# A change to a kernel

A Trainium2 kernel in raw Bass. Each change is traced through the code before it is run; then its result is given, and at the end why.

## The inputs

From the reference program:

~~~python
D_MODEL = 1024
BATCH = 1
SEQ = 512
DEPTH = 2
N_META = 16
D_MIX = D_MODEL
LRU_WIDTH = D_MIX // 2
LRU_HEADS = 8
LRU_HEAD_DIM = LRU_WIDTH // LRU_HEADS
CONV_WIDTH = 4
LRU_C = 8.0
MLA_HEADS = 8
QK_NOPE = 64
QK_ROPE = 32
V_DIM = (D_MIX - LRU_WIDTH) // MLA_HEADS
Q_LORA = 3 * D_MODEL // 8
KV_LORA = D_MODEL // 4
IN_COLS = 2 * LRU_WIDTH + Q_LORA + KV_LORA + QK_ROPE
D_FF = 11 * D_MODEL // 4
ROPE_THETA = 10000.0
Q_BLOCK = 128
EPS = 1e-6
kernel_name = 'hymba_rglru_mla_macaron_sandwich'
~~~

The reference program's inputs, by name, type and shape:

~~~text
x: float32 [1, 512, 1024]
meta_tokens: float32 [16, 1024]
ffn1_pre_g: float32 [2, 1024]
ffn1_w_gate: float32 [2, 1024, 2816]
ffn1_w_up: float32 [2, 1024, 2816]
ffn1_w_down: float32 [2, 2816, 1024]
ffn1_post_g: float32 [2, 1024]
mix_pre_g: float32 [2, 1024]
w_in: float32 [2, 1024, 1696]
lru_conv_w: float32 [2, 4, 512]
lru_conv_b: float32 [2, 512]
lru_w_a: float32 [2, 8, 64, 64]
lru_b_a: float32 [2, 512]
lru_w_x: float32 [2, 8, 64, 64]
lru_b_x: float32 [2, 512]
lru_lambda: float32 [2, 512]
mla_q_norm_g: float32 [2, 384]
mla_w_uq: float32 [2, 384, 768]
mla_kv_norm_g: float32 [2, 256]
mla_w_ukv: float32 [2, 256, 1024]
lru_out_g: float32 [2, 512]
mla_out_g: float32 [2, 512]
w_out: float32 [2, 1024, 1024]
mix_post_g: float32 [2, 1024]
ffn2_pre_g: float32 [2, 1024]
ffn2_w_gate: float32 [2, 1024, 2816]
ffn2_w_up: float32 [2, 1024, 2816]
ffn2_w_down: float32 [2, 2816, 1024]
ffn2_post_g: float32 [2, 1024]
~~~

## The kernel

This version passes the check below. Parts that the changes do not touch are left out, as marked.

~~~python
from contextlib import ExitStack
import numpy as np
import concourse.bass as bass
from concourse import mybir
F32 = mybir.dt.float32
F32R = mybir.dt.float32r
BF16 = mybir.dt.bfloat16
ALU = mybir.AluOpType
ACT = mybir.ActivationFunctionType
AX = mybir.AxisListType
P = 128
EPS = 1e-6
# ... lines 13 to 15 left out
T = N_META + SEQ
HALF = T // 2
D = 1024
DC = D // P
CONV = 4
W = 512
# ... lines 22 to 27 left out
QC = QL // P
KVL = 256
KVC = KVL // P
ROPE_THETA = 10000.0
RING = 4
# ... lines 33 to 46 left out
S_XR, S_CQ, S_GATE, S_CKV, S_KR, S_GR, S_K, S_Q, S_V, S_OUT = 0, 4, 7, 8, 10, 11, 15, 16, 20, 21
MIX_TILES = [DC] * 7 + [2 * WC] + [DC] * 7 + [4 * KVC] + [2 * QC] * 4 + [KVC * 4] + [DC] * DC
# ... lines 49 to 52 left out
FIRST = DC // 2 * P
# ... lines 54 to 56 left out
ACT_ORDER = {
# ... lines 58 to 61 left out
    DC: {(0, 0): [("out", 0)], (0, 1): [("hi", 0)], (0, 2): [("out", 1)], (0, 3): [("hi", 1)], (0, 4): [("out", 2)],
         (0, 5): [("hi", 2)], (0, 6): [("out", 3)], (0, 7): [("hi", 3)],
         (0, 8): [("out", 4), ("out", 5), ("out", 6), ("out", 7)], (1, 4): [("pre", 0)]},
}
POOL_ORDER = {0: {(0, 1): (0,), (0, 3): (1,), (0, 6): (2,), (1, 3): (3,)},
              2: {(0, 3): (0,), (0, 4): (1,), (0, 7): (2,), (1, 1): (3,)},
# ... lines 68 to 85 stand in the diff
    n = 0
# ... lines 87 to 97 stand in the diff
        PAIR_OF[u], NTH[u] = p, taken[p]
        taken[p] += 1
    cycle, turn = (0, 1, 2, 3), 0
    for b in range(NB):
# ... lines 102 to 114 left out
    ARENA = {slot0[b] + S_OUT + m: m - RING for b in range(1, NB, 3) for m in range(RING, DC)}
    PLACE, PREV = {}, {}
# ... lines 117 to 125 left out
    def pair_of(u):
        return PAIR_OF[u]
    def free_for(u):
        return NTH[u] + 1
    def read_out(u):
# ... lines 131 to 138 stand in the diff
        halved = [DC - lead - max(DC - k, lead) for k in split]
        n = sum(w + 2 * k for w, k in zip(whole[:b], halved[:b])) + m + 1 - lead
        return n if m - lead < whole[b] else n + s * halved[b]
    def sq_n(b, m, s=1):
        return events(b, m, s, 0)
# ... lines 144 to 150 stand in the diff
        return 2 * DC * b + DC * s + k + 1
    def hsum_n(b, s, k):
        return 2 * (DC - 1) * b + (DC - 1) * s + k
    with ExitStack() as ctx:
        def sem(name):
            return ctx.enter_context(nc.semaphore(name))
        base = [(nc.sbuf_base + 31) // 32 * 32]
        def sb_at(name, offset, shape, dt):
            return nc.alloc_sbuf_tensor_at(name, shape, dt, offset=offset)
# ... lines 160 to 166 left out
        CH = T * 4
        h = sb("h", [P, DC, T], F32)
        xh_at = base[0]
        xh = sb("xh", [P, DC, T], F32R)
        xl_at = base[0]
        xl = sb("xl", [P, DC, T], F32R)
        tail_step = sb_at("tail_step", xh_at, [P, DC, T], F32)
        f_ffn = sb_at("f_ffn", xl_at, [P, DC, T], F32)
        raw = sb("raw", [P, RING, MAXT * P], F32)
# ... lines 176 to 184 left out
        rs_in = sb("rs_in", [P, T], F32)
        tmp = [sb(f"tmp{i}", [P, T], F32) for i in range(5)]
        small = sb("small", [P, 64], F32)
# ... lines 188 to 193 stand in the diff
            if at is None:
                size = 4
                for s in shape[1:]:
# ... lines 197 to 236 left out
        def w_hi(n):
            return w_mix[ARENA[n]][:, 0, :] if n in ARENA else whi[:, PLACE[n], :]
        def w_lo(n):
            return w_mix[ARENA[n]][:, 1, :] if n in ARENA else wlo[:, PLACE[n], :]
# ... lines 241 to 258 left out
        def col(name, l, k, p=P):
            c = PCOL[name] + k
            return par[0:p, l, c:c + 1]
        def toks(t2, trim):
            return t2[:, N_META:T] if trim else t2[:, 0:T]
        def span(trim, s):
            return (N_META + s * (SEQ // 2), SEQ // 2) if trim else (s * HALF, HALF)
        def half(t2, trim, s):
            t0, nt = span(trim, s)
            return t2[:, t0:t0 + nt]
# ... lines 269 to 276 left out
        def bank(u, trim, s):
            c0 = pair_of(u) * 1024 + s * 512
            return ps[:, c0:c0 + span(trim, s)[1]]
# ... lines 280 to 286 left out
        def halves(t2, trim):
            return toks(t2, trim).rearrange("p (a b) -> p a b", a=2)
        def unit(u, trim, wide=False):
            if wide:
                return pair(pair_of(u))[:, 0:SEQ].rearrange("p (a b) -> p a b", a=2)
            return pair(pair_of(u)).rearrange("p (a b) -> p a b", a=2)[:, :, 0:span(trim, 0)[1]]
        def groups(trim, wide=False):
# ... lines 294 to 303 left out
        first_lo = sem("first_lo")
        rope0_in = sem("rope0_in")
        rope1_in = sem("rope1_in")
# ... lines 307 to 312 stand in the diff
        dve_chain = sem("dve_chain")
        setup_done = sem("setup_done")
        setup_exp = sem("setup_exp")
# ... lines 316 to 329 left out
        silu_ready = sem("silu_ready")
        hid_ready = sem("hid_ready")
        hidh_ready = sem("hidh_ready")
# ... lines 333 to 387 left out
        class Chain:
            def __init__(self, eng, s):
                self.eng, self.s, self.n = eng, s, 0
            def link(self, ins):
                self.n += 1
                ins.then_inc(self.s, 1)
                self.eng.wait_ge(self.s, self.n)
        NQ = 4
# ... lines 396 to 411 left out
        def score_cols(e):
            c0, nk = place(e), keys_of(e % NQ + 1)
            if e % NQ < NQ - 1:
                return ps[:, c0:c0 + nk]
            return ps[:, c0:c0 + 1024].rearrange("p (a b) -> p a b", a=2)[:, :, 0:HALF]
        def turned_cols(e):
# ... lines 418 to 423 stand in the diff
            return l
# ... lines 425 to 432 stand in the diff
                def tokens(i):
                    s, k0, nk = H_PARTS[i]
                    sp.dma_start(h[:, k0:k0 + nk, s * HALF:(s + 1) * HALF],
                                 a["x"][k0:k0 + nk, :, s * HALF:(s + 1) * HALF].rearrange("k p t -> p k t"))\
                        .then_inc(h_in[i], 16)
                g, u = a["ffn1_gate"][0], a["ffn1_up"][0]
                sp.dma_start(raw[:, 0, 0:FIRST], g[0, :, 0:FIRST]).then_inc(first_in, 16)
                tokens(0)
                sp.dma_start(raw[:, 0, FIRST:DC * P], g[0, :, FIRST:DC * P]).then_inc(raw_full[0], 16)
# ... lines 442 to 446 left out
                sp.dma_start(consts[:, :], a["consts"]).then_inc(consts_in, 16)
            for b in range(NB):
                l, s0 = b // 3, slot0[b]
                if b % 3 == 1:
                    for n in range(S_OUT):
                        if n < S_GATE:
                            src = a["w_in"][l, n]
                        elif n == S_GATE:
                            src = a["w_gates"][l]
                        elif n < S_K:
                            src = a["w_in"][l, n - 1]
                        elif n == S_K:
                            src = a["w_k"][l]
                        elif n < S_V:
                            src = a["w_q"][l, n - S_Q]
                        else:
                            src = a["w_v"][l]
                        load(s0 + n, src)
                        if n == RING:
                            sp.wait_ge(slots_used, slot_used(s0 - 1))
                            sp.dma_start(ropet[1][:, :], a["rope"][1]).then_inc(rope1_in, 16)
# ... lines 468 to 488 stand in the diff
                        sp.wait_ge(h_ready, seam_n(NB - 1, s, k))
                    elif k in POOL_TAIL:
                        sp.wait_ge(pool_tail, POOL_TAIL.index(k) + 1)
                    else:
                        sp.wait_ge(dve_tail, DVE_TAIL.index(k) + 1)
                    sp.dma_start(out[k][:, s * (SEQ // 2):(s + 1) * (SEQ // 2)], half(h[:, k, :], True, s))\
                        .then_inc(out_done, 16)
# ... lines 496 to 524 stand in the diff
                for s in range(2):
                    hs = half(tmp[4], trim, s)
                    for k in range(1, DC):
                        for q in order.get((s, k), ()):
                            lo(slot0[b] + q)
                        pool.wait_ge(hsq_ready, seam_n(b, s, k))
                        if k > 1:
                            pool.wait_ge(hsum_ready, hsum_n(b, s, k - 1))
                        nc.gpsimd.tensor_tensor(hs, hs, square_of(k, s, trim), ALU.add)\
# ... lines 534 to 544 stand in the diff
                nc.gpsimd.tensor_tensor(hk, hk, half(tail_step[:, k, :], True, 1), ALU.add).then_inc(pool_tail, 1)
        @block.scalar
        def _(act):
            chain = Chain(act, act_chain)
            act.dma_start(par[:, :, :], a["params"]).then_inc(par_in, 16)
# ... lines 550 to 561 stand in the diff
                                     bias=eps).then_inc(psum_free[pair_of(u)], 1)
                act.wait_ge(psum_free[pair_of(u)], read_out(u))
                return nc.scalar.activation(toks(dst, trim), toks(dst, trim), ACT.Exp, scale=-0.5, bias=bias)
            def rms_ln_half(dst, u, n, trim, s):
                return nc.scalar.activation(half(dst, trim, s), bank(u, trim, s), ACT.Ln, scale=1.0 / n,
# ... lines 567 to 574 left out
            def high_half(b, k, s, l, trim, g):
# ... lines 576 to 581 left out
                nc.scalar.activation(half(xh[:, k, :], trim, s), half(h[:, k, :], trim, s), ACT.Copy,
                                     scale=col(g, l, k)).then_inc(xh_ready, 1)
# ... lines 584 to 602 left out
            def output_chunk(b, m):
# ... lines 604 to 609 left out
                nc.scalar.activation(halves(f(b, m), trim), unit(u, trim, trim), ACT.Copy,
                                     scale=post_gain(b, m)).then_inc(psum_free[pair_of(u)], 1)
            def output_half(b, m, s):
# ... lines 613 to 621 left out
                ins = nc.scalar.activation(half(f(b, m), trim, s), out_bank(b, m, s), ACT.Copy,
                                           scale=post_gain(b, m))
# ... lines 624 to 631 left out
            def seam(b):
                first = DC - split[b - 1] if b else DC
                order = ACT_ORDER[0 if b == 0 else split[b - 1]]
                def at(s, k):
# ... lines 636 to 657 left out
            def first_seam():
                def first_high(q):
                    if q == 0:
                        act.wait_ge(first_in, 16)
                    else:
                        act.wait_ge(raw_full[0], 16)
                    at = slice(q * FIRST, (q + 1) * FIRST)
                    nc.scalar.activation(whi[:, 0, at], raw[:, 0, at], ACT.Copy)\
                        .then_inc(hi_ready if q else first_hi, 1)
# ... lines 667 to 690 left out
            act.wait_ge(setup_done, 1)
            nc.scalar.activation(small[:, 0:depth * WC], small[:, 0:depth * WC], ACT.Exp,
                                 scale=-1.0).then_inc(setup_exp, 1)
# ... lines 694 to 718 stand in the diff
                    output_chunk(b, m)
                    hi(out_slot(b, m) + RING)
            def mixer(b):
                l, s0 = b // 3, slot0[b]
                hi(s0 + 5)
                for c in range(WC):
                    act.wait_ge(xc_ready, WC * l + c + 1)
                    nc.scalar.activation(xch[:, c, :], xc[:, c, :], ACT.Copy).then_inc(xch_ready, 1)
# ... lines 727 to 729 left out
                for g, dst in enumerate((rg, ig)):
                    for c in range(WC):
# ... lines 732 to 734 left out
                        else:
                            act.wait_ge(slots_used, slot_used(s0 + S_GATE))
                        nc.scalar.activation(halves(dst[:, c, :], False), unit(u, False), ACT.Tanh,
                                             scale=0.5, bias=half_b[:, l, g, c:c + 1])\
                            .then_inc(psum_free[pair_of(u)], 1)
                    hi(s0 + 10 + g)
                for c in range(QC):
                    u = U[b, "cq"] + c
                    act.wait_ge(psum_free[pair_of(u)], read_out(u))
                    nc.scalar.activation(cqh[:, c, :], cq[:, c, :], ACT.Copy,
                                         scale=col("mla_q_norm_g", l, c)).then_inc(cqh_ready, 1)
                for c in range(WC):
                    u = U[b, "gate"] + c
                    A, nA = decay[:, 0, l, c:c + 1], decay[:, 1, l, c:c + 1]
                    act.wait_ge(psum_free[pair_of(u)], read_out(u))
# ... lines 750 to 761 left out
                for c in range(KVC):
                    act.wait_ge(ckvn_ready, KVC * l + c + 1)
                    nc.scalar.activation(ckvh[:, c, :], ckv[:, c, :], ACT.Copy,
                                         scale=col("mla_kv_norm_g", l, c)).then_inc(ckvh_ready, 1)
# ... lines 766 to 897 left out
        def _(dve):
# ... lines 899 to 912 left out
            def decay_rates():
                chain.link(nc.vector.tensor_scalar(sm(1), sm(1), 0.0, None, ALU.max))
                dve.wait_ge(setup_exp, 1)
                chain.link(nc.vector.tensor_scalar(sm(2), sm(0), 2.0, None, ALU.add))
                chain.link(nc.vector.reciprocal(sm(2), sm(2)))
                chain.link(nc.vector.tensor_tensor(sm(2), sm(0), sm(2), ALU.mult))
                chain.link(nc.vector.tensor_tensor(sm(3), sm(2), sm(2), ALU.mult))
                terms = [1.0 / (2 * i + 1) for i in range(9)]
                chain.link(nc.vector.tensor_scalar(sm(0), sm(3), terms[8], terms[7], ALU.mult, ALU.add))
                for i in range(6, -1, -1):
                    chain.link(nc.vector.tensor_tensor(sm(0), sm(0), sm(3), ALU.mult))
                    chain.link(nc.vector.tensor_scalar(sm(0), sm(0), terms[i], None, ALU.add))
                chain.link(nc.vector.tensor_tensor(sm(0), sm(0), sm(2), ALU.mult))
                chain.link(nc.vector.scalar_tensor_tensor(sm(0), sm(0), 2.0, sm(1), ALU.mult, ALU.add))
                nc.vector.tensor_scalar(decay[:, 0, :, :], sm(0), -LRU_C / 2, None, ALU.mult)
                nc.vector.tensor_scalar(decay[:, 1, :, :], sm(0), LRU_C / 2, None, ALU.mult)\
                    .then_inc(sp_ready, 1)
                dve.wait_ge(consts_in, 16)
                nc.vector.tensor_copy(identb[:, :], ident)
                nc.vector.tensor_copy(maskb[:, :], consts[:, C_MASK:C_MASK + P])
            def seam(b):
# ... lines 934 to 946 left out
                def operand_lo(k, s):
                    dve.wait_ge(xh_ready, seam_n(b, s, k))
                    nc.vector.scalar_tensor_tensor(half(xl[:, k, :], trim, s), half(h[:, k, :], trim, s),
                                                   col(g, l, k), half(xh[:, k, :], trim, s).bitcast(F32),
                                                   ALU.mult, ALU.subtract).then_inc(xl_ready, 1)
                def tail():
                    for k in range(DC + 1):
                        if k < DC:
                            nc.vector.tensor_tensor(half(tail_step[:, k, :], trim, 1), half(f(b - 1, k), trim, 1),
                                                    bank(U[b, "post"], trim, 1), ALU.mult).then_inc(step_ready, 1)
# ... lines 957 to 978 left out
            def first_seam():
                def low(n, part):
                    at = slice(0, DC * P) if part is None else slice(part * FIRST, (part + 1) * FIRST)
                    if part == 0:
                        dve.wait_ge(first_hi, 1)
# ... lines 984 to 990 stand in the diff
                                                   col("ffn1_pre_g", 0, k), half(xh[:, k, :], False, s).bitcast(F32),
                                                   ALU.mult, ALU.subtract).then_inc(xl_ready, 1)
                def add(k, s):
# ... lines 994 to 997 left out
                    nc.vector.tensor_tensor(hs, hs, square_of(k, s, False), ALU.add).then_inc(hsum_ready, 1)
# ... lines 999 to 1016 left out
            def add_square(b, m, s=None):
                trim = trimmed(b)
                part = toks if s is None else lambda t2, trim: half(t2, trim, s)
# ... lines 1020 to 1024 left out
                nc.vector.tensor_tensor(acc, acc, part(tmp[m % 2], trim), ALU.add).then_inc(sum_ready, 1)
            def output_sum(b):
                for m in range(1, DC - split[b]):
                    add_square(b, m)
                for m in range(max(DC - split[b], 1), DC - 1):
                    add_square(b, m, 0)
# ... lines 1031 to 1061 stand in the diff
                nc.vector.tensor_tensor(halves(dst, False), unit(u, False), halves(rs_in, False),
                                        ALU.mult).then_inc(psum_free[pair_of(u)], 1)
                dve.wait_ge(psum_free[pair_of(u)], read_out(u))
            def mixer(b):
                l, s0 = b // 3, slot0[b]
                dve.wait_ge(rs_pre, 2 * (b + 1))
                dve.wait_ge(slots_used, slot_used(s0))
                nc.vector.memset(xr[:, :, 0:CONV - 1], 0.0)
                for c in range(WC):
# ... lines 1071 to 1075 left out
                    for k in range(CONV - 1):
                        ins = nc.vector.scalar_tensor_tensor(x, xr[:, c, k:k + T], col(cw, l, k * WC + c), x,
# ... lines 1078 to 1082 left out
                for c in range(WC):
                    dve.wait_ge(xch_ready, WC * l + c + 1)
                    nc.vector.tensor_tensor(xcl[:, c, :], xc[:, c, :], xch[:, c, :].bitcast(F32),
                                            ALU.subtract).then_inc(xcl_ready, 1)
# ... lines 1087 to 1090 left out
                for c in range(QC):
                    dve.wait_ge(cqh_ready, QC * l + c + 1)
                    nc.vector.scalar_tensor_tensor(cql[:, c, :], cq[:, c, :], col("mla_q_norm_g", l, c),
                                                   cqh[:, c, :].bitcast(F32), ALU.mult,
                                                   ALU.subtract).then_inc(cql_ready, 1)
# ... lines 1096 to 1198 left out
                def head_out(hd):
                    H = HEADS * l + hd
# ... lines 1201 to 1248 left out
                for c in range(WC):
# ... lines 1250 to 1256 left out
                    nc.vector.scalar_tensor_tensor(xl[:, WC + c, N_META:T], pr[:, 0:SEQ], g,
                                                   xh[:, WC + c, N_META:T].bitcast(F32), ALU.mult,
                                                   ALU.subtract).then_inc(psum_free[pair_of(u)], 1)
                output_sum(b)
            def square_sum(b, name, z, nch, n0, acc, done):
                for c in range(nch):
# ... lines 1263 to 1266 left out
                    else:
                        chain.link(nc.vector.tensor_tensor(tmp[4][:, :], z[:, c, :], z[:, c, :], ALU.mult))
                        ins = nc.vector.tensor_tensor(acc[:, :], acc[:, :], tmp[4][:, :], ALU.add)
# ... lines 1270 to 1277 left out
                else:
                    ffn(b)
            seam(NB)
# ... lines 1281 to 1287 stand in the diff
            with pe.Fori(0, WARM_UP // 8):
                for _ in range(8):
                    nc.tensor.matmul(pair(3)[:, 0:P], maskb[:, :], maskb[:, :], start=True, stop=True)
            def mm(o, w, x, start, stop):
                return nc.tensor.matmul(o, w, x, start=start, stop=stop)
            def tile(u, n, t, xhk, xlk, grp, first, last):
                pr = pair(pair_of(u))
                wh, wl = w_hi(n)[:, t * P:(t + 1) * P], w_lo(n)[:, t * P:(t + 1) * P]
                for w, x, start, stop in ((wh, xhk, first, False), (wh, xlk, False, False),
                                          (wl, xhk, False, last)):
# ... lines 1298 to 1316 stand in the diff
                    if b == q == 0:
                        pe.wait_ge(first_lo, 1)
                    else:
                        slot_in(n + q)
                    unit_free(u + q)
# ... lines 1322 to 1337 left out
                for q in range(3):
# ... lines 1339 to 1344 left out
                    ins.then_inc(slots_used, 1)
# ... lines 1346 to 1379 left out
            def half_sum(u, trim, s, srcs, done, last=None):
                for i, src in enumerate(srcs):
                    if last is not None and i == len(srcs) - 1:
                        pe.wait_ge(sq_ready, last)
# ... lines 1384 to 1392 left out
            def stat_out(b, s):
# ... lines 1394 to 1396 left out
                half_sum(U[b + 1, "post"], trimmed(b), s, [tmp[4], tmp[(DC - 1) % 2]], stat_post,
                         sq_n(b, DC - 1, s))
            def ffn(b):
                s0 = slot0[b]
# ... lines 1401 to 1409 stand in the diff
                grp = groups(False)
                opening(b, U[b, "xr"], s0, False)
                for c in range(3, WC):
                    product(U[b, "xr"] + c, s0 + S_XR + c, False, led=c > 3, leads=True)
# ... lines 1414 to 1419 left out
                for g in range(2 * WC):
# ... lines 1421 to 1425 left out
                    ins.then_inc(gate_mm if g < 2 * WC - 1 else slots_used, 1)
# ... lines 1427 to 1438 left out
                pe.wait_ge(psum_free[pair_of(ukr)], read_out(ukr))
# ... lines 1440 to 1484 left out
                def out_part(m, s, k0, k1):
                    u, n = out_unit(b, m, s), out_slot(b, m)
                    t0, nt = span(trim, s)
# ... lines 1488 to 1630 left out
    L, H, n, _ = w.shape
# ... lines 1632 to 1664 left out
    FC = d_ff // P
# ... lines 1666 to 1670 left out
        arrays[f + "_gate"] = _tiles(g[f + "_w_gate"], DC, FC)
        arrays[f + "_up"] = _tiles(g[f + "_w_up"], DC, FC)
        arrays[f + "_down"] = _tiles(g[f + "_w_down"], FC, DC).reshape(depth, DC, P, 2, FC // 2 * P)\
# ... lines 1674 to 1693 left out
    arrays["w_out"] = _tiles(g["w_out"], DC, DC)
# ... lines 1695 to 1703 left out
~~~

## The check

Each version is built for the chip and then run in the instruction-level simulator with its race detector on. The run must end, and the outputs must be finite and agree with the reference within bounds. A version can fail by a data race, a semaphore race, a deadlock, NaN or inf, wrong values, a read of memory that it has not written, or a refusal by the build. The simulator fills memory that was never written with NaN and refuses most reads of bytes that still belong to an earlier tile. The race detector takes semaphore waits and drains, with what follows from them, as order. Queue order serves between TensorE's matmuls and transposes, except in the row-tile case below; on another engine it does not order a compute instruction's write after an earlier compute instruction's read, whatever the distance. It also counts as data races, when nothing orders them, two engines on one PSUM bank and 32-partition quadrant, reads included; two matmuls from different row tiles of one tiling mode into one bank and quadrant; and two Pool instructions in which different Q7 cores both read or both write the same 16 partitions, the cores being counted from each operand's start partition. A wait on an engine's compute instruction covers its earlier compute instructions. Most reads of SBUF or PSUM bytes last written under another tensor's name are refused, padding included.

## Change 1, to the kernel above

~~~diff
--- before.py
+++ after.py
@@ -68,18 +68,47 @@
               DC: {(0, 2): (0,), (0, 4): (1,), (0, 6): (2,), (1, 1): (3,)}}
 POOL_TAIL = (1, 3, 5)
 DVE_TAIL = (0, 2, 4, 6, 7)
+STRASSEN = (4, 5, 7, 8, 10, 11, 12, 13)
+KH = DC // 2
+T_SUMS = 4
 def build_program(nc, a, out, depth, d_ff):
     FC = d_ff // P
     FH = FC // 2
     MAXT = max(FH, DC)
     NB = 3 * depth
     assert FC % 2 == 0 and FC >= 6
+    assert FC - DC > max(STRASSEN) and FC - DC - 4 > min(STRASSEN) > 3
     tiles = []
     slot0 = []
+    TILES_OF, DOWN0, KIND, STRASSEN_N = {}, {}, {}, {}
     for b in range(NB):
         slot0.append(len(tiles))
-        tiles += MIX_TILES if b % 3 == 1 else [DC] * (2 * FC) + [FH] * (2 * DC)
+        if b % 3 == 1:
+            tiles += MIX_TILES
+            continue
+        for m in range(FC):
+            n = len(tiles)
+            if m in STRASSEN:
+                TILES_OF[b, m] = (n, n + 1, n + 2, n + 3)
+                for i, kind in enumerate(("gate", "s13", "s2up", "s4")):
+                    KIND[n + i] = kind
+                    STRASSEN_N[n + i] = (len(KIND) - 1) // 4
+                tiles += [DC, DC, DC, KH]
+            else:
+                TILES_OF[b, m] = (n, n + 1)
+                tiles += [DC, DC]
+        DOWN0[b] = len(tiles)
+        tiles += [FH] * (2 * DC)
     NSLOT = len(tiles)
+    LO_DVE = {0, 1, 2} | {n for n in KIND if KIND[n] != "gate"}
+    LO_N, LOADED_N = {}, {}
+    made, loaded = {True: 0, False: 0}, [0] * RING
+    for n in range(NSLOT):
+        made[n in LO_DVE] += 1
+        LO_N[n] = made[n in LO_DVE]
+        if KIND.get(n) not in ("s13", "s4"):
+            loaded[n % RING] += 1
+        LOADED_N[n] = loaded[n % RING]
     MIX_UNITS = dict(xr=WC, cq=QC, gate=2 * WC, ckv=KVC, statq=1, kr=1, statkv=1, gr=WC, sel=1,
                      k=4, q=HEADS, statl=1, v=len(V_UNITS), tr=WC, out=DC)
     U = {}
@@ -87,11 +116,21 @@
     for b in range(NB):
         U[b, "post"] = U[b, "pre"] = n
         n += 1
-        parts = MIX_UNITS if b % 3 == 1 else dict(gu=2 * FC, out=DC)
+        parts = MIX_UNITS if b % 3 == 1 else dict(gu=2 * FC + len(STRASSEN), out=DC)
         for name, k in parts.items():
             U[b, name] = n
             n += k
     U[NB, "post"] = n
+    GATE_U, UP_U, FIRST_U = {}, {}, {}
+    for b in range(NB):
+        if b % 3 != 1:
+            n = U[b, "gu"]
+            for m in range(FC):
+                FIRST_U[b, m] = n
+                n += m in STRASSEN
+                GATE_U[b, m], UP_U[b, m] = n, n + 1
+                n += 2
+            FIRST_U[b, FC] = n
     PAIR_OF, NTH = {}, {}
     taken = [0] * 4
     def take(u, p):
@@ -131,8 +170,6 @@
         return NTH[u] + 2
     def slot_used(n):
         return n + 1 + RING
-    def lo_made(n):
-        return n + 1 + RING
     split = [DC if b % 3 == 1 else 2 for b in range(NB)]
     def events(b, m, s, lead):
         whole = [max(DC - k - lead, 0) for k in split]
@@ -144,7 +181,7 @@
     def sum_n(b, m, s=1):
         return events(b, m, s, 1)
     def out_slot(b, m):
-        return slot0[b] + (S_OUT + m if b % 3 == 1 else 2 * FC + 2 * m + 1)
+        return slot0[b] + S_OUT + m if b % 3 == 1 else DOWN0[b] + 2 * m + 1
     def half_n(b, m):
         return sum(split[:b]) + m - (DC - split[b]) + 1
     def seam_n(b, s, k):
@@ -188,6 +225,10 @@
         arena = base[0]
         hidh = sb_at("hidh", arena, [P, FC, T], F32R)
         hidl = sb_at("hidl", arena + FC * CH, [P, FC, T], F32R)
+        t_hi = sb_at("t_hi", arena + (FC - DC) * CH, [P, KH, T_SUMS, HALF], F32R)
+        t_lo = sb_at("t_lo", arena + (2 * FC - DC) * CH, [P, KH, T_SUMS, HALF], F32R)
+        t_in = sb_at("t_in", arena + (FC - DC - 4) * CH, [P, 2, T], F32)
+        t_sum = sb_at("t_sum", arena + (FC - DC - 2) * CH, [P, T_SUMS, HALF], F32)
         off = [arena]
         def over(name, shape, dt, at=None):
             t = sb_at(name, off[0] if at is None else at, shape, dt)
@@ -307,6 +348,15 @@
         raw_full = [sem(f"raw_full{i}") for i in range(RING)]
         hi_ready = sem("hi_ready")
         lo_ready = sem("lo_ready")
+        lo_dve = sem("lo_dve")
+        w_sums = sem("w_sums")
+        t_in_ready = sem("t_in_ready")
+        t_sum_ready = sem("t_sum_ready")
+        t_hi_ready = sem("t_hi_ready")
+        t_lo_ready = sem("t_lo_ready")
+        part_mm = sem("part_mm")
+        part_copied = sem("part_copied")
+        part_added = sem("part_added")
         slots_used = sem("slots_used")
         psum_free = [sem(f"psum_free{i}") for i in range(4)]
         act_chain = sem("act_chain")
@@ -418,6 +468,13 @@
             return ps[:, place(e):place(e) + (e % NQ + 2) * P]
         def meta_turned(c, n):
             return ps[0:N_META, 3 * 512 + c:3 * 512 + c + n]
+        def wait_lo(eng, n):
+            eng.wait_ge(lo_dve if n in LO_DVE else lo_ready, LO_N[n])
+        def raw_reusable(eng, n):
+            if n >= RING:
+                wait_lo(eng, n - RING)
+                if KIND.get(n - RING) in ("gate", "s2up"):
+                    eng.wait_ge(w_sums, 3 * STRASSEN_N[n - RING] + 3)
         def block_of(j):
             return (0, N_META) if j == 0 else (N_META + (j - 1) * P, P)
         def n_meta_layers(l):
@@ -425,8 +482,8 @@
         block = ctx.enter_context(nc.Block())
         @block.sync
         def _(sp):
-            def load(n, src, adv=0):
-                sp.wait_ge(lo_ready, n + 1 + adv)
+            def load(n, src):
+                raw_reusable(sp, n)
                 k = tiles[n] * P
                 sp.dma_start(raw[:, n % RING, 0:k], src).then_inc(raw_full[n % RING], 16)
             def first_loads():
@@ -468,21 +525,19 @@
                         if n == S_K:
                             sp.wait_ge(cql_ready, QC * (l + 1))
                             sp.dma_start(ropet[0][:, :], a["rope"][0]).then_inc(rope0_in, 16)
-                    with sp.Fori(0, DC // 4) as j:
-                        for m in range(4):
-                            load(s0 + S_OUT + m, a["w_out"][l, j * 4 + m], j * 4)
+                    for m in range(DC):
+                        load(s0 + S_OUT + m, a["w_out"][l, m])
                 else:
                     name = "ffn1" if b % 3 == 0 else "ffn2"
                     if b == 0:
                         first_loads()
-                    with sp.Fori(1 if b == 0 else 0, FC // 2) as j:
-                        for m in range(2):
-                            load(s0 + 2 * m, a[name + "_gate"][l, j * 2 + m], j * 4)
-                            load(s0 + 2 * m + 1, a[name + "_up"][l, j * 2 + m], j * 4)
-                    with sp.Fori(0, DC // 2) as j:
-                        for m in range(2):
-                            for q in range(2):
-                                load(s0 + 2 * FC + 2 * m + q, a[name + "_down"][l, j * 2 + m, q], j * 4)
+                    for m in range(2 if b == 0 else 0, FC):
+                        n = TILES_OF[b, m]
+                        load(n[0], a[name + "_gate"][l, m])
+                        load(n[2 if m in STRASSEN else 1], a[name + "_up"][l, m])
+                    for m in range(DC):
+                        for q in range(2):
+                            load(DOWN0[b] + 2 * m + q, a[name + "_down"][l, m, q])
             for s in range(2):
                 for k in range(DC):
                     if s == 0:
@@ -496,29 +551,14 @@
             sp.wait_ge(out_done, 16 * 2 * DC)
         @block.gpsimd
         def _(pool):
-            def lo(n, adv=0):
-                pool.wait_ge(hi_ready, n + 1 + adv)
+            def lo(n):
+                pool.wait_ge(hi_ready, n + 1)
                 r, k = n % RING, tiles[n] * P
                 for p in range(LO_PARTS):
                     at = slice(p * k // LO_PARTS, (p + 1) * k // LO_PARTS)
                     ins = nc.gpsimd.tensor_tensor(w_lo(n)[:, at], raw[:, r, at], w_hi(n)[:, at].bitcast(F32),
                                                   ALU.subtract)
                 ins.then_inc(lo_ready, 1)
-            def lo_run(first, last):
-                n = first
-                while n < last:
-                    k = n
-                    while k < last and tiles[k] == tiles[n] and (k in ARENA) == (n in ARENA):
-                        k += 1
-                    rounds = (k - n) // RING
-                    if rounds > 1 and n not in ARENA:
-                        with pool.Fori(0, rounds) as j:
-                            for m in range(RING):
-                                lo(n + m, j * RING)
-                        n += rounds * RING
-                    while n < k:
-                        lo(n)
-                        n += 1
             def seam(b):
                 trim = b > 0 and trimmed(b - 1)
                 order = POOL_ORDER[split[b - 1] if b else 0]
@@ -534,11 +574,12 @@
                             .then_inc(hsum_ready, 1)
             for b in range(NB):
                 if b == 0:
-                    pool.wait_ge(lo_ready, lo_made(RING - 2))
                     lo(RING - 1)
                 else:
                     seam(b)
-                lo_run(slot0[b] + RING, slot0[b + 1] if b + 1 < NB else NSLOT)
+                for n in range(slot0[b] + RING, slot0[b + 1] if b + 1 < NB else NSLOT):
+                    if n not in LO_DVE:
+                        lo(n)
             for i, k in enumerate(POOL_TAIL):
                 pool.wait_ge(step_ready, seam_n(NB - 1, 1, k))
                 hk = half(h[:, k, :], True, 1)
@@ -550,12 +591,15 @@
             def tables(i):
                 act.add_instruction(mybir.InstLoadActFuncSet(name=nc.get_next_instruction_name(),
                                                              act_func_set_id=i, ins=[], outs=[]))
-            def hi(n, adv=0):
+            def hi(n):
                 if n < NSLOT:
                     r, k = n % RING, tiles[n] * P
                     if n in PREV:
-                        act.wait_ge(slots_used, slot_used(PREV[n]) + adv)
-                    act.wait_ge(raw_full[r], 16 * (n // RING + 1) + adv * 4)
+                        act.wait_ge(slots_used, slot_used(PREV[n]))
+                    if KIND.get(n) in ("s13", "s2up", "s4"):
+                        act.wait_ge(w_sums, 3 * STRASSEN_N[n] + ("s13", "s2up", "s4").index(KIND[n]) + 1)
+                    else:
+                        act.wait_ge(raw_full[r], 16 * LOADED_N[n])
                     nc.scalar.activation(w_hi(n)[:, 0:k], raw[:, r, 0:k], ACT.Copy).then_inc(hi_ready, 1)
             def inv_rms(dst, u, n, trim=False, bias=0.0):
                 nc.scalar.activation(halves(dst, trim), unit(u, trim), ACT.Ln, scale=1.0 / n,
@@ -694,25 +738,59 @@
             def ffn(b):
                 s0, f0 = slot0[b], (b // 3 * 2 + b % 3 // 2) * FC
                 u0, trim = U[b, "gu"], b > 0 and trimmed(b - 1)
-                def hidden(m, it=0):
-                    adv = it * RING
-                    ug = u0 + 2 * m
-                    mm = m + 2 * it
-                    act.wait_ge(psum_free[pair_of(ug)], read_out(ug) + it)
+                F = b // 3 * 2 + b % 3 // 2
+                g = ("ffn1_pre_g", "mix_pre_g", "ffn2_pre_g")[b % 3]
+                def silu(m):
+                    ug = GATE_U[b, m]
+                    act.wait_ge(psum_free[pair_of(ug)], read_out(ug))
                     nc.scalar.activation(toks(tmp[2], trim), toks(tmp[0], trim), ACT.Silu).then_inc(silu_ready, 1)
-                    if m > 0:
-                        hi(s0 + 2 * m + RING, adv)
-                    act.wait_ge(hid_ready, f0 + mm + 1)
-                    nc.scalar.activation(toks(hidh[:, mm, :], trim), toks(tmp[3], trim),
+                def hid_hi(m):
+                    act.wait_ge(hid_ready, f0 + m + 1)
+                    nc.scalar.activation(toks(hidh[:, m, :], trim), toks(tmp[3], trim),
                                          ACT.Copy).then_inc(hidh_ready, 1)
-                    hi(s0 + 2 * m + 1 + RING, adv)
-                hidden(0)
-                hidden(1)
-                with act.Fori(0, FC // 2 - 2) as j:
-                    hidden(2, j)
-                    hidden(3, j)
-                hidden(FC - 2)
-                hidden(FC - 1)
+                def sum_inputs(k):
+                    if k:
+                        act.wait_ge(t_sum_ready, KH * F + k)
+                    for i in range(2):
+                        c = k + i * KH
+                        ins = nc.scalar.activation(toks(t_in[:, i, :], trim), toks(h[:, c, :], trim), ACT.Copy,
+                                                   scale=col(g, b // 3, c))
+                    ins.then_inc(t_in_ready, 1)
+                def sum_hi(k):
+                    act.wait_ge(t_sum_ready, KH * F + k + 1)
+                    nt = span(trim, 0)[1]
+                    nc.scalar.activation(t_hi[:, k, :, 0:nt], t_sum[:, :, 0:nt], ACT.Copy).then_inc(t_hi_ready, 1)
+                def part_copy(m):
+                    q = STRASSEN_N[TILES_OF[b, m][0]]
+                    act.wait_ge(part_mm, 2 * q + 1)
+                    if q:
+                        act.wait_ge(part_added, 6 * q)
+                    nc.scalar.activation(half(tmp[4], trim, 0), bank(FIRST_U[b, m], trim, 0), ACT.Copy)\
+                        .then_inc(part_copied, 1)
+                sum_inputs(0)
+                for m in range(FC):
+                    n = TILES_OF[b, m]
+                    if m in STRASSEN:
+                        part_copy(m)
+                        for i in range(3):
+                            hi(n[i] + RING)
+                        silu(m)
+                        hi(n[3] + RING)
+                        hid_hi(m)
+                        continue
+                    silu(m)
+                    if m:
+                        hi(n[0] + RING)
+                    if m == 2:
+                        sum_hi(2)
+                        sum_inputs(3)
+                    hid_hi(m)
+                    hi(n[1] + RING)
+                    if m < 2:
+                        sum_hi(m)
+                        sum_inputs(m + 1)
+                    elif m == 2:
+                        sum_hi(3)
                 tables(LN_EXP_TABLES)
                 for m in range(DC - split[b]):
                     hi(out_slot(b, m) - 1 + RING)
@@ -984,7 +1062,7 @@
                     else:
                         dve.wait_ge(hi_ready, n + 1)
                     nc.vector.tensor_tensor(wlo[:, n, at], raw[:, n, at], whi[:, n, at].bitcast(F32), ALU.subtract)\
-                        .then_inc(first_lo if part == 0 else lo_ready, 1)
+                        .then_inc(first_lo if part == 0 else lo_dve, 1)
                 def operand_lo(k, s):
                     dve.wait_ge(xh_ready, seam_n(0, s, k))
                     nc.vector.scalar_tensor_tensor(half(xl[:, k, :], False, s), half(h[:, k, :], False, s),
@@ -1031,31 +1109,146 @@
             def ffn(b):
                 s0, f0 = slot0[b], (b // 3 * 2 + b % 3 // 2) * FC
                 u0, trim = U[b, "gu"], b > 0 and trimmed(b - 1)
-                def hidden(m, it=0):
-                    adv, mm = it * RING, m + 2 * it
-                    ug, uu = u0 + 2 * m, u0 + 2 * m + 1
-                    dve.wait_ge(slots_used, slot_used(s0 + 2 * m) + adv)
-                    nc.vector.tensor_tensor(halves(tmp[0], trim), unit(ug, trim, trim and m > 1), halves(rs_in, trim),
-                                            ALU.mult).then_inc(psum_free[pair_of(ug)], 1)
-                    dve.wait_ge(slots_used, slot_used(s0 + 2 * m + 1) + adv)
-                    nc.vector.tensor_tensor(halves(tmp[1], trim), unit(uu, trim, trim and m > 0), halves(rs_in, trim),
-                                            ALU.mult).then_inc(psum_free[pair_of(uu)], 1)
-                    dve.wait_ge(psum_free[pair_of(uu)], read_out(uu) + it)
-                    dve.wait_ge(silu_ready, f0 + mm + 1)
+                F = b // 3 * 2 + b % 3 // 2
+                def gate(m):
+                    ug = GATE_U[b, m]
+                    if m in STRASSEN:
+                        dve.wait_ge(part_added, 6 * STRASSEN_N[TILES_OF[b, m][0]] + 6)
+                    else:
+                        dve.wait_ge(slots_used, slot_used(TILES_OF[b, m][0]))
+                    nc.vector.tensor_tensor(halves(tmp[0], trim),
+                                            unit(ug, trim, trim and m > 1 and m not in STRASSEN),
+                                            halves(rs_in, trim), ALU.mult).then_inc(psum_free[pair_of(ug)], 1)
+                def up(m):
+                    uu = UP_U[b, m]
+                    if m not in STRASSEN:
+                        dve.wait_ge(slots_used, slot_used(TILES_OF[b, m][1]))
+                    nc.vector.tensor_tensor(halves(tmp[1], trim),
+                                            unit(uu, trim, trim and m > 0 and m not in STRASSEN),
+                                            halves(rs_in, trim), ALU.mult).then_inc(psum_free[pair_of(uu)], 1)
+                def hid(m):
+                    uu = UP_U[b, m]
+                    dve.wait_ge(psum_free[pair_of(uu)], read_out(uu))
+                    dve.wait_ge(silu_ready, f0 + m + 1)
                     nc.vector.tensor_tensor(toks(tmp[3], trim), toks(tmp[2], trim), toks(tmp[1], trim),
                                             ALU.mult).then_inc(hid_ready, 1)
-                    dve.wait_ge(hidh_ready, f0 + mm + 1)
-                    nc.vector.tensor_tensor(toks(hidl[:, mm, :], trim), toks(tmp[3], trim),
-                                            toks(hidh[:, mm, :], trim).bitcast(F32),
+                def hid_lo(m):
+                    dve.wait_ge(hidh_ready, f0 + m + 1)
+                    nc.vector.tensor_tensor(toks(hidl[:, m, :], trim), toks(tmp[3], trim),
+                                            toks(hidh[:, m, :], trim).bitcast(F32),
                                             ALU.subtract).then_inc(hidl_ready, 1)
+                def t_sums(k):
+                    dve.wait_ge(t_in_ready, KH * F + k + 1)
+                    dve.wait_ge(t_lo_ready, KH * F + k)
+                    (a0, nt), (a1, _) = span(trim, 0), span(trim, 1)
+                    b11, b12 = t_in[:, 0, a0:a0 + nt], t_in[:, 0, a1:a1 + nt]
+                    b21, b22 = t_in[:, 1, a0:a0 + nt], t_in[:, 1, a1:a1 + nt]
+                    t1, t2, t3, t4 = [t_sum[:, i, 0:nt] for i in range(T_SUMS)]
+                    chain.link(nc.vector.tensor_tensor(t1, b12, b11, ALU.subtract))
+                    nc.vector.tensor_tensor(t3, b22, b12, ALU.subtract)
+                    chain.link(nc.vector.tensor_tensor(t2, b22, t1, ALU.subtract))
+                    nc.vector.tensor_tensor(t4, b21, t2, ALU.subtract).then_inc(t_sum_ready, 1)
+                def t_low(k):
+                    dve.wait_ge(t_hi_ready, KH * F + k + 1)
+                    nt = span(trim, 0)[1]
+                    nc.vector.tensor_tensor(t_lo[:, k, :, 0:nt], t_sum[:, :, 0:nt],
+                                            t_hi[:, k, :, 0:nt].bitcast(F32), ALU.subtract).then_inc(t_lo_ready, 1)
+                def sums(n):
+                    kind = KIND.get(n)
+                    if kind is None or kind == "gate":
+                        return
+                    r, q, c = n % RING, STRASSEN_N[n], KH * P
+                    left, right = slice(0, c), slice(c, 2 * c)
+                    if kind == "s13":
+                        raw_reusable(dve, n)
+                        dve.wait_ge(raw_full[(n - 1) % RING], 16 * LOADED_N[n - 1])
+                        dve.wait_ge(raw_full[(n + 1) % RING], 16 * LOADED_N[n + 1])
+                        gate_w, up_w = raw[:, (n - 1) % RING, :], raw[:, (n + 1) % RING, :]
+                        nc.vector.tensor_tensor(raw[:, r, left], up_w[:, left], up_w[:, right], ALU.add)
+                        ins = nc.vector.tensor_tensor(raw[:, r, right], gate_w[:, left], up_w[:, left], ALU.subtract)
+                    elif kind == "s2up":
+                        dve.wait_ge(w_sums, 3 * q + 1)
+                        ins = nc.vector.tensor_tensor(raw[:, r, left], raw[:, (n - 1) % RING, left],
+                                                      raw[:, (n - 2) % RING, left], ALU.subtract)
+                    else:
+                        raw_reusable(dve, n)
+                        dve.wait_ge(w_sums, 3 * q + 2)
+                        ins = nc.vector.tensor_tensor(raw[:, r, left], raw[:, (n - 3) % RING, right],
+                                                      raw[:, (n - 1) % RING, left], ALU.subtract)
+                    ins.then_inc(w_sums, 1)
+                def low(n):
+                    if n in LO_DVE:
+                        dve.wait_ge(hi_ready, n + 1)
+                        k = tiles[n] * P
+                        nc.vector.tensor_tensor(w_lo(n)[:, 0:k], raw[:, n % RING, 0:k], w_hi(n)[:, 0:k].bitcast(F32),
+                                                ALU.subtract).then_inc(lo_dve, 1)
+                def strassen_sums(m, part):
+                    n, z = TILES_OF[b, m], FIRST_U[b, m]
+                    q = STRASSEN_N[n[0]]
+                    x, y = half(tmp[4], trim, 0), half(tmp[4], trim, 1)
+                    c11, c12 = bank(GATE_U[b, m], trim, 0), bank(GATE_U[b, m], trim, 1)
+                    c21, c22 = bank(UP_U[b, m], trim, 0), bank(UP_U[b, m], trim, 1)
+                    if part == 0:
+                        dve.wait_ge(part_copied, q + 1)
+                        dve.wait_ge(slots_used, slot_used(n[0]))
+                        nc.vector.tensor_tensor(c11, x, c11, ALU.add).then_inc(part_added, 1)
+                    elif part == 1:
+                        dve.wait_ge(part_added, 6 * q + 1)
+                        dve.wait_ge(part_mm, 2 * q + 2)
+                        nc.vector.tensor_tensor(x, x, bank(z, trim, 1), ALU.add).then_inc(part_added, 1)
+                        dve.wait_ge(part_added, 6 * q + 2)
+                        dve.wait_ge(slots_used, slot_used(n[1]))
+                        nc.vector.tensor_tensor(y, x, bank(z, trim, 0), ALU.add).then_inc(psum_free[pair_of(z)], 1)
+                        dve.wait_ge(psum_free[pair_of(z)], read_out(z))
+                        nc.vector.tensor_tensor(x, x, c22, ALU.add).then_inc(part_added, 1)
+                        dve.wait_ge(part_added, 6 * q + 3)
+                        nc.vector.tensor_tensor(c22, y, c22, ALU.add).then_inc(part_added, 1)
+                    elif part == 2:
+                        dve.wait_ge(slots_used, slot_used(n[2]))
+                        nc.vector.tensor_tensor(c21, y, c21, ALU.add).then_inc(part_added, 1)
+                    else:
+                        dve.wait_ge(slots_used, slot_used(n[3]))
+                        nc.vector.tensor_tensor(c12, x, c12, ALU.add).then_inc(part_added, 1)
                 dve.wait_ge(rs_pre, 2 * (b + 1))
-                hidden(0)
-                if b == 0:
-                    decay_rates()
-                hidden(1)
-                with dve.Fori(0, FC // 2 - 1) as j:
-                    hidden(2, j)
-                    hidden(3, j)
+                for m in range(FC):
+                    n = TILES_OF[b, m]
+                    nxt = [i + RING for i in n]
+                    sums(nxt[0])
+                    if m in STRASSEN:
+                        strassen_sums(m, 0)
+                        sums(nxt[1])
+                        low(nxt[0])
+                        sums(nxt[2])
+                        low(nxt[1])
+                        strassen_sums(m, 1)
+                        strassen_sums(m, 2)
+                        low(nxt[2])
+                        strassen_sums(m, 3)
+                        gate(m)
+                        up(m)
+                        sums(nxt[3])
+                        hid(m)
+                        low(nxt[3])
+                        hid_lo(m)
+                        continue
+                    gate(m)
+                    if 1 <= m <= 3:
+                        t_low(m if m == 3 else m - 1)
+                    if m == 2:
+                        t_sums(2)
+                    sums(nxt[1])
+                    low(nxt[0])
+                    up(m)
+                    hid(m)
+                    if m == 2:
+                        t_low(2)
+                        t_sums(3)
+                    low(nxt[1])
+                    hid_lo(m)
+                    if m < 2:
+                        t_sums(m)
+                    if b == m == 0:
+                        decay_rates()
                 output_sum(b)
             def scaled(dst, u, n):
                 dve.wait_ge(slots_used, slot_used(n))
@@ -1281,7 +1474,6 @@
         @block.tensor
         def _(pe):
             pe.sem_inc(slots_used, RING)
-            pe.sem_inc(lo_ready, RING)
             for i in range(4):
                 pe.sem_inc(psum_free[i], 1)
             pe.wait_ge(zeros_ready, 1)
@@ -1298,19 +1490,51 @@
                     for t0, nt, c0 in grp:
                         ins = mm(pr[:, c0:c0 + nt], w, x[:, t0:t0 + nt], start, stop)
                 return ins
-            def slot_in(n, adv=0):
-                pe.wait_ge(lo_ready, lo_made(n) + adv)
-            def unit_free(u, it=0):
-                pe.wait_ge(psum_free[pair_of(u)], free_for(u) + it)
-            def product(u, n, trim, adv=0, it=0, led=False, leads=False):
-                slot_in(n, adv)
+            def slot_in(n):
+                wait_lo(pe, n)
+            def unit_free(u):
+                pe.wait_ge(psum_free[pair_of(u)], free_for(u))
+            def product(u, n, trim, led=False, leads=False, lead=None):
+                slot_in(n)
                 if not led:
-                    unit_free(u, it)
+                    unit_free(u)
                 for k in range(DC):
                     if leads and k == DC - 1:
-                        unit_free(u + 1, it)
+                        unit_free(u + 1 if lead is None else lead)
                     ins = tile(u, n, k, xh[:, k, :], xl[:, k, :], groups(trim, trim), k == 0, k == DC - 1)
                 ins.then_inc(slots_used, 1)
+            def strassen(b, m, trim, following):
+                n, z, ug, uu = TILES_OF[b, m], FIRST_U[b, m], GATE_U[b, m], UP_U[b, m]
+                q = STRASSEN_N[n[0]]
+                (a0, nt), (a1, _) = span(trim, 0), span(trim, 1)
+                def part(slot, right, operand, o, lead=None):
+                    for k in range(KH):
+                        if lead is not None and k == KH - 1:
+                            unit_free(lead)
+                        c = ((KH if right else 0) + k) * P
+                        wh, wl = w_hi(slot)[:, c:c + P], w_lo(slot)[:, c:c + P]
+                        xhk, xlk = operand(k)
+                        mm(o, wh, xhk, k == 0, False)
+                        mm(o, wh, xlk, False, False)
+                        ins = mm(o, wl, xhk, False, k == KH - 1)
+                    return ins
+                def tokens(upper, at):
+                    return lambda k: (xh[:, k + upper * KH, at:at + nt], xl[:, k + upper * KH, at:at + nt])
+                def sums(i):
+                    return lambda k: (t_hi[:, k, i, 0:nt], t_lo[:, k, i, 0:nt])
+                slot_in(n[0])
+                part(n[0], False, tokens(0, a0), bank(z, trim, 0), ug).then_inc(part_mm, 1)
+                part(n[0], True, tokens(1, a0), bank(ug, trim, 0), uu).then_inc(slots_used, 1)
+                slot_in(n[1])
+                pe.wait_ge(t_lo_ready, KH * (b // 3 * 2 + b % 3 // 2) + KH)
+                part(n[1], False, sums(0), bank(uu, trim, 1))
+                pe.wait_ge(part_copied, q + 1)
+                part(n[1], True, sums(2), bank(z, trim, 0)).then_inc(slots_used, 1)
+                slot_in(n[2])
+                part(n[2], False, sums(1), bank(z, trim, 1)).then_inc(part_mm, 1)
+                part(n[2], True, sums(3), bank(uu, trim, 0)).then_inc(slots_used, 1)
+                slot_in(n[3])
+                part(n[3], False, tokens(1, a1), bank(ug, trim, 1), following).then_inc(slots_used, 1)
             def opening(b, u, n, trim):
                 first, second = groups(trim)
                 for q in range(3):
@@ -1401,9 +1625,13 @@
                 u0, tin = U[b, "gu"], b > 0 and trimmed(b - 1)
                 opening(b, u0, s0, tin)
                 product(u0 + 3, s0 + 3, tin, leads=True)
-                with pe.Fori(0, FC // 2 - 1) as j:
-                    for m in range(4):
-                        product(u0 + 4 + m, s0 + 4 + m, tin, adv=j * RING, it=j, led=True, leads=True)
+                for m in range(2, FC):
+                    n, following = TILES_OF[b, m], FIRST_U[b, m + 1]
+                    if m in STRASSEN:
+                        strassen(b, m, tin, following)
+                    else:
+                        product(GATE_U[b, m], n[0], tin, led=True, leads=True)
+                        product(UP_U[b, m], n[1], tin, led=True, leads=True, lead=following)
                 output(b, [(hidh[:, k, :], hidl[:, k, :]) for k in range(FC)])
             def mixer(b):
                 l, s0 = b // 3, slot0[b]
~~~

### Trace

1. Hunks in diff order.
- Slot tables: a `STRASSEN` chunk takes four slots (gate, s13, s2up, s4); `LO_DVE`, `LO_N`, `LOADED_N`.
- Units: `gu` 44 to 52; `FIRST_U`, `GATE_U`, `UP_U`.
- `lo_made` removed; `out_slot` uses `DOWN0`.
- `t_hi`, `t_lo`, `t_in`, `t_sum` overlay `hidh`/`hidl`.
- Nine semaphores; `wait_lo`, `raw_reusable`.
- SP and Pool: loops unrolled; Pool skips `LO_DVE` and loses one wait.
- ACT: `hi` waits on `w_sums`; `sum_inputs`, `sum_hi`, `part_copy` into `tmp[4]`.
- DVE: first `low` increments `lo_dve`; `t_sums`, `sums`, `strassen_sums` writing PSUM.
- PE: no preset of `lo_ready`; `strassen`.

2. Numbers. FC=22, T=528, HALF=264, CH=2112. Asserts: 14>13, 10>4>3. Block 0 slots: m0..3 are 0–7, m4 8–11, m5 12–15, m6 16–17, m7 18–21, m8 22–25, m9 26–27, m10..13 28–43, m14..21 44–59, `DOWN0`=60, 76 in all. 76 and 52 remain multiples of 4. The lines assigning pairs, `PLACE` and `PREV` are left out; the removed loops added 1 per four units and 4 per four slots, which shows a four-cycle.

3. Overlays. `t_in` is `hidh` chunks 10–11, `t_sum` 4·264·4=4224 bytes is chunks 12–13, `t_hi` 16896 bytes is chunks 14–21, `t_lo` the same chunks of `hidl`. No growth. Is `t_hi` overwritten while PE reads it? The last reader is m=13; `hid_hi(14)` waits `hid_ready`, which follows `slots_used` for slot 44. `t_in` and `t_sum` are dead after m=3. With trim, writes and reads both use `0:nt` and tokens 16:528, so no foreign bytes are read. `sum_inputs(0)` writes the arena after ACT's seam; the seam's waits and the mixer's arena layout are left out.

4. Algebra. A11/A12 are gate left/right, A21/A22 up left/right. s13 holds A21+A22 and A11−A21; s2up left becomes S1−A11; s4 is A12−S2. t1=B12−B11, t2=B22−t1, t3=B22−B12, t4=B21−t2, the negated Winograd T4. x=P1; c11=P1+A12·B21; x+=S2·t2; y=x+S3·t3; x+=S1·t1; c22=y+S1·t1; c21=y+A22·t4; c12=x+S4·B22. All four match. Every operand keeps a hi/lo split of float32 sums.

5. Token sums, F=0. DVE: `t_sums(0)` in m0; m1 `t_low(0)`, `t_sums(1)`; m2 `t_low(1)`, `t_sums(2)`, `t_low(2)`, `t_sums(3)`; m3 `t_low(3)`. ACT issues `sum_hi(2)`, `sum_inputs(3)` before `hid_hi(2)`, `sum_hi(3)` after it: no cycle. Is `t_sum` rewritten under `t_low`'s read? `dve.wait_ge(t_lo_ready, KH * F + k)` closes it, and carries ACT's read through `t_hi_ready`. `t_in` is guarded by `t_sum_ready`. t1 and t2 are linked before being read. PE waits `t_lo_ready` ≥ 4F+4.

6. Raw ring. `sums(9)` at m2 waits lo 5, `raw_full` of slots 8 and 10; load 10 needs lo 6, whose `hi(6)` is issued at m1. `sums(10)` overwrites up-left after `w_sums`≥1 covers both s13 reads; `sums(11)` waits lo 7 and `w_sums`≥2. Loads 12 and 14 wait `w_sums`≥3. `hi(10)` sees the DMA'd right half through DVE's `raw_full` wait.
`raw_reusable` has no `w_sums` wait for an s13 slot: is it overwritten under s2up's read? Successors by DMA are 13→17, 23→27, 41→45. In m4, m7, m12 the order is `sums(nxt[2])` then `low(nxt[1])`, so the `lo_dve` wait covers the earlier DVE read. Successors by DVE (9→13, 19→23, 29→33, 33→37, 37→41) follow the `3 * q + 2` wait in s4. Closed in all eight cases.

7. Progress through Strassen trips. m4: `low(13)` needs `hi(13)`, which needs slot 9 consumed; PE needs `part_copied`≥1, issued first by ACT. `low(14)` follows part 2, slot 10 consumed. `sums(15)` precedes `hid(4)`, matching ACT's `silu`, `hi(15)`, `hid_hi`. m5: `sums(19)` needs load 20, hence lo 16 from `hi(16)` earlier in m5. m6 handles 20, 21; m8 `sums(29)` needs lo 26, likewise earlier. m13's successors 44–47 are plain. Nothing waits on a later instruction of its own chain.

8. PSUM. z, ug, uu and `following` are four successive pairs; each unit increments `psum_free` once, z by the `y` instruction. Do two engines meet in a bank? ACT reads z bank 0 after `part_mm`≥2q+1; PE rewrites it after `part_copied`≥q+1. DVE touches c11 after slot n0 while PE later writes ug's other bank; z bank 1 after `part_mm`≥2q+2; z bank 0 and c22 after slot n1; c21 after n2; c12 after n3. ug and uu are freed by the `lead` wait before their first write. Each group opens with `k == 0` as start; the Trainium skill's PSUM — Partial Sum Buffer says this clears bits in that bank only, and that VectorE may take one PSUM tensor input and write 4-byte types. Each add has one PSUM input and writes float32. With trim the Strassen units are read non-wide, matching `bank`.

9. `tmp[4]`. `part_added` gains 1+3+1+1=6 per q. `part_copy` waits 6q before rewriting x; for q=0, `part_mm` covers PE's earlier statistic read. `x += c22` follows `read_out(z)`, covering y's read of x; the c22 write follows `6 * q + 3`. `gate` waits 6q+6 and so also orders `up` and the next y write. `tmp[3]` reuse is still ordered: `silu_ready` follows `gate(m+1)`, which comes after `hid_lo(m)` on DVE.

10. Removed waits. Pool's wait on `lo_made(RING - 2)` ordered DVE and Pool increments of one semaphore; now DVE alone increments `lo_dve` (slots 0–2 give 1–3) and Pool alone `lo_ready` (slot 3 gives 1). The preset is replaced by `if n >= RING`. `raw_full` counts skip s13 and s4, which are never loaded. Nine more semaphores; the total is not printed.

11. Weighing. No printed line yields a race, a cycle, a foreign read or a wrong term. The remainder lies in unprinted lines and in added rounding against the bounds. The riskiest new access is the DMA into ring slots 17, 27 and 45 over s13 data, closed by `wait_lo(eng, n - RING)` with `low(nxt[1])` placed after `sums(nxt[2])`. The version should pass.

Verdict before the run: it passes the check (chance of passing: 75 in 100).

### Result

The version passed the check. It also gave the right result on a Trainium2 chip.

## Why change 1 passed

A near version failed with a data race:

~~~text
RaceCondition: Single-core race (core 0)
WRITE(t_sum_76) without proper synchronization with prior op READ(t_sum_76) which is DVE instruction #86, but this WRITE is only synchronized with DVE instructions through #84.
Prior Instruction I-5578 : DVE TensorTensor wait:S[t_hi_ready]>=2 out=[dt.float32r@t_lo_74_set+1056:[[4224, 128], [1, 1056]]] in=[dt.float32@t_sum_76_set:[[1056, 128], [1, 1056]], dt.float32@t_hi_73_set+1056:[[4224, 128], [1, 1056]]] op=AluOpType.subtract  update:S[t_lo_ready]++1
[cut]
~~~

From that version to this one (the hunks that bear on the fault; 13 others are left out):

~~~diff
--- before.py
+++ after.py
@@ -1137,4 +1140,5 @@
                 def t_sums(k):
                     dve.wait_ge(t_in_ready, KH * F + k + 1)
+                    dve.wait_ge(t_lo_ready, KH * F + k)
                     (a0, nt), (a1, _) = span(trim, 0), span(trim, 1)
                     b11, b12 = t_in[:, 0, a0:a0 + nt], t_in[:, 0, a1:a1 + nt]
~~~

The thinnest place is `t_sum`, one buffer reused for every k. `t_low(k)` reads all of it on VectorE, and `t_sums(k + 1)` rewrites it on the same engine.

At m == 2 the two are adjacent: `t_low(1)` and then `t_sums(2)`. The near version's message shows this pair. The prior read waits `t_hi_ready>=2` and writes `t_lo` at +1056 elements, which is 4·264, so k=1 with F=0. The message as cut does not print the writer, which is likely the `t1` subtract of `t_sums(2)`.

In the near version `t_sums` held only the `t_in_ready` wait before its first write. ACT raises that after `t_sum_ready`, so it reaches the previous `t_sums`, not the later `t_low`. The deciding rule comes from the check: outside TensorE, queue order does not order a compute instruction's write after an earlier compute instruction's read.

This version adds `dve.wait_ge(t_lo_ready, KH * F + k)`. For `t_sums(2)` it waits for 2, the increment made by `t_low(1)` itself. It guards `t_low(2)` before `t_sums(3)` in the same way, with value 3.

The Trainium skill's VectorE: DVE Perf Modes page measures stale data for a same-engine read after write and does not state the write-after-read case. Whether the near version would go wrong on a chip is not run.

The trace in hindsight. Step 5 decided it: it asked whether `t_sum` is rewritten under `t_low`'s read and named the `t_lo_ready` wait that the near version lacks.

Step 6 is right at "issued at m1": `hi(n[0] + RING)` for slots (2, 3) gives `hi(6)` at m=1, so that stands. The count "all eight cases" also holds: 9, 13, 19, 23, 29, 33, 37, 41.

Steps 2, 3, 8 and 10 rested on left-out lines: the pair cycle, `PLACE` and `PREV`, the seam's waits before `sum_inputs(0)`, and the semaphore total. Step 9's q=0 case also leaned on unprinted statistic code. The pass settles these and the rounding doubt of step 11.

To carry over. When a change adds a scratch buffer that one non-TensorE engine both reads and rewrites each trip, find, before the rewrite, that engine's wait that follows from the increment of the reader or of a later compute instruction of the engine, or an explicit drain. A wait that arrives through another engine covers only the instructions up to the one that engine waited for.
